# A change to a kernel

A Trainium2 kernel in Tile. Each change is traced through the code before it is run; then its result is given, and at the end why.

## The inputs

From the reference program:

~~~python
D_MODEL = 2048
BATCH = 1
SEQ = 256
DEPTH = 1
CHUNK = 64
LEFT_CHUNKS = 8
BAND = (LEFT_CHUNKS + 1) * CHUNK
MEM_LEN = 256
A_HEADS = 16
A_HEAD_DIM = 64
A_WIDTH = A_HEADS * A_HEAD_DIM
MAX_REL = 128
B_HEADS = 16
QK_NOPE = 128
QK_ROPE = 64
V_HEAD = 128
Q_LORA = 512
KV_LORA = 512
ROPE_THETA = 10000.0
B_WIDTH = B_HEADS * V_HEAD
Q_BLOCK = 128
X_HEADS = 4
X_HEAD_DIM = D_MODEL // X_HEADS
D_FF = 5504
N_BRANCH = 2
IN_SPLITS = (A_WIDTH, 2 * A_WIDTH, 3 * A_WIDTH, 3 * A_WIDTH + Q_LORA,
             3 * A_WIDTH + Q_LORA + KV_LORA + QK_ROPE)
IN_COLS = 3 * A_WIDTH + Q_LORA + KV_LORA + QK_ROPE + N_BRANCH * D_MODEL
ALPHA = (2.0 * DEPTH) ** 0.25
BETA = (8.0 * DEPTH) ** -0.25
LN_EPS = 1e-5
RMS_EPS = 1e-6
NEG_INF = -1e30
kernel_name = 'hybrid_chunked_mla_macaron_deepnorm'
~~~

The reference program's inputs, by name, type and shape:

~~~text
x: float32 [1, 256, 2048]
mem: float32 [1, 256, 2048]
ffn1_w_in: float32 [1, 2048, 11008]
ffn1_w_out: float32 [1, 5504, 2048]
ln_ffn1_g: float32 [1, 2048]
ln_ffn1_b: float32 [1, 2048]
w_in: float32 [1, 2048, 8256]
gate_bias: float32 [1, 4096]
rel_bias: float32 [1, 16, 257]
q_a_norm: float32 [1, 512]
w_q_b: float32 [1, 512, 3072]
kv_a_norm: float32 [1, 512]
w_kv_b: float32 [1, 512, 4096]
w_o_a: float32 [1, 1024, 2048]
w_o_b: float32 [1, 2048, 2048]
w_out: float32 [1, 2048, 2048]
ln_mix_g: float32 [1, 2048]
ln_mix_b: float32 [1, 2048]
mem_ln_g: float32 [1, 2048]
mem_ln_b: float32 [1, 2048]
w_xq: float32 [1, 2048, 2048]
w_xkv: float32 [1, 2048, 4096]
w_xo: float32 [1, 2048, 2048]
ln_x_g: float32 [1, 2048]
ln_x_b: float32 [1, 2048]
ffn2_w_in: float32 [1, 2048, 11008]
ffn2_w_out: float32 [1, 5504, 2048]
ln_ffn2_g: float32 [1, 2048]
ln_ffn2_b: float32 [1, 2048]
~~~

## The kernel

This version passes the check below. Parts that the changes do not touch are left out, as marked.

~~~python
import math
from contextlib import ExitStack, nullcontext
import concourse.bass as bass
import concourse.tile as tile
from concourse import mybir
from concourse.masks import make_identity
from concourse._compat import with_exitstack
F32 = mybir.dt.float32
F32R = mybir.dt.float32r
I32 = mybir.dt.int32
U16 = mybir.dt.uint16
AF = mybir.ActivationFunctionType
# ... lines 13 to 15 left out
P = 128
S = 256
# ... lines 18 to 29 left out
SUMS_XV = {4: ("H5", 0), 6: ("H5", 1), 2: None}
SUMS_XO = {2: None, 4: ("H2", 0), 6: ("H2", 1)}
# ... lines 32 to 69 left out
class Sums:
    def __init__(self, ap, tags, stage=None):
        self.ap, self.m, self.tags, self.stage = ap, ap.shape[1] // 4, tags, stage
class Kernel:
    def __init__(self, ctx, tc, t, out):
        self.tc, self.nc, self.t, self.out = tc, tc.nc, t, out
        def pool(name, bufs=1, **kw):
            return ctx.enter_context(tc.tile_pool(name=name, bufs=bufs, **kw))
        self.const = pool("const")
        self.wraw = pool("wraw", 3)
        self.whi = pool("whi", UNITS)
        self.wlo = pool("wlo", UNITS)
        self.blocks = pool("blocks")
        self.res = pool("res")
        self.work = pool("work", 4)
        self.small = pool("small", 4)
        self.ps_mm = pool("ps_mm", 4, space=PSUM)
        self.ps_at = pool("ps_at", 4, space=PSUM)
        self.items = []
        self.uid = 0
        self.chain = None
        self.cut = False
    def name(self, s):
        self.uid += 1
        return f"{s}_{self.uid}"
    def block(self, tag, shape=(P, 8, S), dt=F32):
        return self.blocks.tile(list(shape), dt, tag=tag, name=self.name(tag))
# ... lines 97 to 103 stand in the diff
        return self.small.tile([P, n], dt, tag=tag, name=self.name(tag), **({"bufs": bufs} if bufs else {}))
    def mm_tile(self):
        return self.ps_mm.tile([P, 512], F32, tag="mm", name=self.name("mm"))
    def at_tile(self):
        return self.ps_at.tile([P, 512], F32, tag="at", name=self.name("at"))
    def vec(self, name, j):
        return self.vecs[:, VEC[name][0] + j:VEC[name][0] + j + 1]
    def add(self, fn, *weights, held=0, prio=0):
        self.items.append((fn, weights, held, prio))
    def prio(self, offset):
        return self.tc.high_priority(offset=offset) if offset else nullcontext()
    def collect(self, build, *args):
        kept, self.items = self.items, []
        build(*args)
        got, self.items = self.items, kept
        return got
    def weave(self, main, side, prio=SOON):
        for i in range(len(main) + 1):
            for f in side.get(i, ()):
                self.add(f, prio=prio, held=main[i][2] if i < len(main) else 0)
            if i < len(main):
                self.items.append(main[i])
    def run(self):
        queue = [w if isinstance(w, (tuple, Sums)) else (w, None) for _, ws, _, _ in self.items for w in ws]
        ready, nxt, live = [], 0, 0
        def slots(w):
            return 0 if isinstance(w, tuple) and w[1] else 1
        raws, sums = {}, {}
        def fetch(i):
            if i not in raws:
                ap = queue[i].ap if isinstance(queue[i], Sums) else queue[i][0]
                raws[i] = self.raw_tile()
                self.last_load = self.nc.sync.dma_start(raws[i][:, :ap.shape[1]], ap)
            return raws[i]
        def form_sums(i):
            if i < len(queue) and isinstance(queue[i], Sums) and i not in sums:
                raw, home = fetch(i), queue[i].stage
                sums[i] = self.weight_sums(raw, queue[i].m, self.block(home, (P, 2048)) if home else self.raw_tile())
        def load(i):
            w = queue[i]
            raw = fetch(i)
            form_sums(i)
            if isinstance(w, Sums):
                n = 4 * w.m
                got = self.halves(raw[:, w.m:n], *self.unit()), self.halves(
                    sums[i][:, :n], *(self.block(g, (P, 2048), F32R) for g in w.tags))
            else:
                ap, tags = w
                hi, lo = (self.block(g, (P, 2048), F32R) for g in tags[:2]) if tags else self.unit()
                got = self.halves(raw[:, :ap.shape[1]], hi, lo)
            form_sums(i + 1)
            return got
        def early(w):
            return not isinstance(w, Sums) and w[1] is not None and len(w[1]) > 2
        def ahead(need, held):
            if nxt < need:
                return True
# ... lines 161 to 176 stand in the diff
        two = [v.rearrange("p (a m) -> p a m", a=2) for v in (t[:, :2 * m], raw[:, m:3 * m])]
        self.nc.vector.tensor_tensor(two[0], two[1], raw[:, :m].unsqueeze(1).to_broadcast([P, 2, m]), ALU.add)
        for a, b in ((2, 0), (3, 2)):
            self.nc.vector.tensor_tensor(t[:, a * m:a * m + m], t[:, b * m:b * m + m],
                                         raw[:, a * m:a * m + m], ALU.add)
        return t
    def split(self, src, hi, lo):
        self.nc.scalar.copy(hi, src)
        self.nc.vector.tensor_tensor(lo, src, hi.bitcast(F32), ALU.subtract)
    def halves(self, src, hi, lo):
# ... lines 187 to 193 stand in the diff
    def mm_wide(self, ps, w, x, kts=range(KT), c=0):
        n = len(kts)
        hi, lo = ([v[:, c + j * P:c + (j + 1) * P] for j in range(n)] for v in w)
        for j, kt in enumerate(kts):
            self.nc.tensor.matmul(ps, hi[j], x.both(kt), start=(j == 0), stop=False)
        for j, kt in enumerate(kts):
            self.last_mm = self.nc.tensor.matmul(ps[:, :S], lo[j], x.at(0, kt), start=False, stop=(j == n - 1))
    def total(self, ps, out=None, scale=1.0):
        t = self.w1()
        if scale == 1.0:
            self.nc.scalar.copy(t, ps[:, S:])
            self.nc.vector.tensor_tensor(t if out is None else out, t, ps[:, :S], ALU.add)
        else:
            self.nc.scalar.mul(t, ps[:, S:], scale)
            self.nc.vector.scalar_tensor_tensor(t if out is None else out, ps[:, :S], scale, t, ALU.mult, ALU.add)
        return t
    def mm_tok(self, ps, tt, w, x, kts, start, stop, c=0, m=512):
        n = len(kts)
        for wi in range(2):
            for j, kt in enumerate(kts):
                for xi in range(2 - wi):
                    self.last_mm = self.nc.tensor.matmul(
                        ps, x.at(xi, kt)[:, tt * P:(tt + 1) * P], w[wi][:, j * 512 + c:j * 512 + c + m],
                        start=(start and j + wi + xi == 0), stop=(stop and j == n - 1 and wi == 1),
                    )
    def mm_pair(self, ps, w, n, x, kts, first, last):
        for wi in range(2):
            for j, kt in enumerate(kts):
                for tt in range(2):
                    for g in range(2):
                        c = (2 * j + g) * n
                        for xi in range(2 - wi):
                            self.last_mm = self.nc.tensor.matmul(
# ... lines 227 to 229 left out
    def sum_forms(self, x, k, out):
        nc = self.nc
        v, f = self.w2((P, 2, S)), self.w2((P, 4, P))
# ... lines 233 to 237 left out
        if isinstance(out, list):
# ... lines 239 to 255 left out
    def mm_sums(self, ps, qs, w, m, x, forms, k, first, last):
# ... lines 257 to 259 left out
        for v, parts in (
# ... lines 261 to 267 left out
            for wi in range(2):
                for bank, a, c, own in parts:
                    for xi in range(2 - wi):
                        self.last_mm = self.nc.tensor.matmul(
                            bank[:, :m], a[xi], v[wi][:, c * m:(c + 1) * m],
                            start=own and first and wi + xi == 0, stop=own and last and wi == 1)
    def rsqrt(self, v, y, a):
        nc = self.nc
        nc.vector.tensor_scalar(y.bitcast(I32), v.bitcast(I32), -0.5, float(MAGIC), ALU.mult, ALU.add)
        nc.vector.tensor_scalar(v, v, -0.5, None, ALU.mult)
        for _ in range(3):
            if v.shape[1] == 1:
                nc.vector.tensor_scalar(a, y, y, v, ALU.mult, ALU.mult)
                nc.vector.tensor_scalar(y, a, 1.5, y, ALU.add, ALU.mult)
            else:
                nc.vector.tensor_tensor(a, y, y, ALU.mult)
                nc.vector.tensor_tensor(a, a, v, ALU.mult)
                nc.vector.scalar_tensor_tensor(y, a, 1.5, y, ALU.add, ALU.mult)
# ... lines 286 to 289 left out
    def ln_scale(self, st, plain=False):
        nc = self.nc
        mv, v, y, a = (self.sm(k, n, bufs=2) for k, n in (("mv", 2), ("v", 1), ("y", 1), ("a", 1)))
        nc.vector.bn_aggr(mv, st)
        nb = self.sm("nb", 1, bufs=2)
        if plain:
            nc.vector.tensor_scalar(nb, mv[:, 0:1], -1.0, None, ALU.mult)
        nc.vector.tensor_scalar(v, mv[:, 1:2], LN_EPS, None, ALU.add)
        self.rsqrt(v, y, a)
        if not plain:
            self.chain = nc.vector.scalar_tensor_tensor(nb, mv[:, 0:1], -1.0, y, ALU.mult, ALU.mult)
        return mv[:, 0:1], y, nb
    def ln_T(self, h, mr, tt, ln, xT, qs=range(4)):
        nc = self.nc
        mean, r, nb = mr
        for q in qs:
            hs = h[:, q * 512:(q + 1) * 512]
            if q % 2 == 0:
                nc.vector.tensor_scalar(hs, hs, mean, r, ALU.subtract, ALU.mult)
# ... lines 309 to 311 left out
            with self.tc.issue_after(self.last_mm.ins):
# ... lines 313 to 315 left out
            v = self.w2((P, 4, P))
            for j in range(4):
                kt = 4 * q + j
                g, b = self.vec(ln + "_g", kt), self.vec(ln + "_b", kt)
                src = ps[:, j * P:(j + 1) * P]
                if j % 2 == 0:
                    nc.scalar.activation(v[:, j, :], src, AF.Identity, bias=b, scale=g)
                else:
                    nc.vector.tensor_scalar(v[:, j, :], src, g, b, ALU.mult, ALU.add)
            hi, lo = (xT.blk(s, 4 * q, 4)[:, :, tt * P:(tt + 1) * P] for s in (0, 1))
            self.split(v, hi, lo)
    def ln_steps(self, ln, st, x):
        def steps(tt):
            e = {}
            def scale():
                e["mr"] = self.ln_scale(st[tt])
            def quarters(qs):
                def fn():
                    if tt == 0 and qs[0] == 0:
                        x["T"] = self.act(["T0", "T1", "T2", "T3"])
                    self.ln_T(self.h[tt], e["mr"], tt, ln, x["T"], qs)
                return fn
            return [scale], [quarters((0, 1))], [quarters((2, 3))]
        return steps
    def gb_apply(self, i, h, qs=range(4)):
        nc = self.nc
        for q in qs:
            cs = slice(q * 512, (q + 1) * 512)
            g, b = self.w2(), self.w2()
            nc.gpsimd.dma_start(g, self.t["gb"][i, 0:1, cs].to_broadcast([P, 512]))
            nc.gpsimd.dma_start(b, self.t["gb"][i, 1:2, cs].to_broadcast([P, 512]))
            for tt in range(2):
                hs = h[tt][:, cs]
                nc.vector.tensor_tensor(hs, hs, g, ALU.mult)
                nc.vector.tensor_tensor(hs, hs, b, ALU.add)
    def setup(self):
        nc, t = self.nc, self.t
        self.ones = self.w1((P, P))
        nc.vector.memset(self.ones, 1.0)
        nc.scalar.activation(self.sm("first", 1, bufs=1), self.ones[:, 0:1], AF.Silu)
        self.vecs = self.const.tile([P, N_VEC], F32, name="vecs")
        self.rope = self.const.tile([P, 2, S], F32, name="rope")
        self.ident = self.const.tile([P, P], F32, name="ident")
        make_identity(nc, self.ident)
        self.mask = self.const.tile([P, 3 * P], F32, name="mask")
        nc.gpsimd.memset(self.mask, 0.0)
        self.mask_out(self.mask)
        self.krope = self.const.tile([P, 2, S], F32, name="krope")
        nc.gpsimd.memset(self.krope, 0.0)
        self.h = [self.res.tile([P, D], F32, tag=f"h{i}", name=f"h{i}") for i in range(2)]
    def mask_out(self, b):
        for c in (64, 320):
            self.nc.gpsimd.memset(b[0:64, c:c + 64], NEG)
    def start(self):
        nc, t = self.nc, self.t
        xT = self.act(["T0", "T1", "T2", "T3"])
        warm = self.at_tile()
        for _ in range(WARM):
            nc.tensor.matmul(warm[:, :P], self.ones, self.ones, start=True, stop=True)
        ps, qs, fx = self.group_tiles(0), {}, {}
        xr = self.block("H0", (P, KT // 2, S)), self.block("H1", (P, KT // 2, S))
        v = [xr[k // 4][:, k % 4 * 2:k % 4 * 2 + 2, :] for k in range(KT // 2)]
        def x_load(q, k, step=2):
            for i in range(0, 2, step):
                q.dma_start(v[k][:, i:i + step, :], t["xT"][:, 2 * k + i:2 * k + i + step, :])
        x_load(nc.scalar, 0, 1)
        for k in range(KT // 2):
            raw = self.raw_tile()
            src = t["ffn1_w_in"][0, :, k * 2048:(k + 1) * 2048]
            n = (512, 1024, 2048)[min(k, 2)]
            for c in range(0, 2048, n):
                nc.sync.dma_start(raw[:, c:c + n], src[:, c:c + n])
            if k + 1 < KT // 2:
                x_load(nc.sync, k + 1)
            for i in range(0, 2, 1 if k == 0 else 2):
                m = 1 if k == 0 else 2
                hi, lo = (xT.blk(a, 2 * k + i, m) for a in (0, 1))
                if k == 0:
                    nc.vector.tensor_copy(hi, v[k][:, i:i + m, :])
                    nc.vector.tensor_tensor(lo, v[k][:, i:i + m, :], hi.bitcast(F32), ALU.subtract)
                else:
                    self.split(v[k], hi, lo)
            if k in AT_FIRST:
                if not qs:
                    qs.update((a, self.group_tile(1)) for a in range(4))
                self.forms_step(fx, SUMS_IN, k, lambda: xT, False)()
                t4 = self.weight_sums(raw, 512, self.block("H5", (P, 2048)))
                w = self.halves(raw[:, 512:], *self.unit()), self.halves(
                    t4, *(self.block(g, (P, 2048), F32R) for g in SUM_HOME[0]))
                self.mm_sums(ps, qs, w, 512, xT, fx[k], 2 * k, k == AT_FIRST[0], k == AT_FIRST[-1])
                continue
            w = self.unit()
            for c in range(0, 2048, 512 if k == 0 else 1024):
                d = c + (512 if k == 0 else 1024)
                self.split(raw[:, c:d], w[0][:, c:d], w[1][:, c:d])
            self.mm_pair(ps, w, 512, xT, (2 * k, 2 * k + 1), k == 0, k == KT // 2 - 1)
        return xT, (ps, qs, fx)
    def load_rest(self):
        nc, t = self.nc, self.t
        with self.tc.issue_after(self.last_load.ins):
            for tt in range(2):
                nc.sync.dma_start(self.h[tt], t["x"][tt])
            nc.sync.dma_start(self.vecs, t["vecs"])
            nc.sync.dma_start(self.rope, t["rope"])
    def raw_tile(self):
        return self.wraw.tile([P, 2048], F32, tag="raw", name=self.name("raw"))
    def unit(self):
        return (self.whi.tile([P, 2048], F32R, tag="hi", name=self.name("hi")),
                self.wlo.tile([P, 2048], F32R, tag="lo", name=self.name("lo")))
    def ffn(self, tag, xT, st, first=None, steps=None, late=None, before=None, tags=None):
        t = self.t
        f0 = bank = 0
        turn = None
        fx = {}
        for half, nf in enumerate(F_SPLIT):
            hid, fh, homes = Act([]), {}, SUMS_OUT[half]
            end = half == len(F_SPLIT) - 1
            form = lambda c, fh=fh, homes=homes, hid=hid: self.forms_step(fh, homes, c, lambda: hid)
            for g in range(-(-nf // 4)):
                j, n = f0 // 4 + g, min(4, nf - 4 * g)
                qs, ps = {}, {}
                if j == 2 and first is not None:
                    self.add(self.load_rest)
                if j == 0 and first is not None:
                    main, (ps, qs, fx) = [], first
                    self.add(lambda qs=qs: self.shared(qs, 512), prio=SOON)
                elif j == 0 and before:
                    main = self.collect(self.first_group, tag, xT, before, ps, fx)
                else:
                    src = t[tag + "_w_in"][j] if n == 4 else t[tag + "_w_in_r"][0]
                    main = self.collect(self.pair_group, bank, src, n * P, KT, xT, SUMS_IN, fx, ps, qs, None, SUM_HOME + ("H5",))
                self.weave(main, turn or {}, prio=0)
                for c, (home, _) in homes.items():
                    if home == "X1" and c // 2 == g - 1:
                        self.add(form(c))
                hidden, turn = self.hidden(ps, bank, g, n, hid, qs)
                self.add(hidden, prio=SOON)
                if before and 2 <= j < 6:
                    self.add(lambda q=j - 2: self.gb_apply(2, self.h, (q,)), prio=LATE)
                if j == 0 and first is not None:
                    for c in set(SUMS_IN) - set(AT_FIRST):
                        self.add(self.forms_step(fx, SUMS_IN, c, xT, False))
                bank ^= 1
            if end and late:
                self.add(late)
                self.add(lambda: setattr(self, "cut", True))
            def out(hid=hid):
                x = lambda: hid
                src = [t[tag + "_w_out"][g, :, f0 * 1024:(f0 + nf) * 1024] for g in range(2)]
                self.out_pair(bank, src[0], 0, nf, x, homes, fh, half == 0, st if end else None,
                              SUM_HOME + ("H5",) if end else SUM_HOME)
                if end:
                    self.out_proj(tag + "_w_out_r", nf, x, False, st, steps, tags, 2, cut=tags is None)
                else:
                    self.out_pair(bank ^ 1, src[1], 1, nf, x, homes, fh, half == 0, None)
            main = self.collect(out)
# ... lines 472 to 478 stand in the diff
            self.weave(main, side, prio=0)
            turn = None
            f0 += nf
    def out_pair(self, bank, src, g, nk, x, at, fx, scale, st, sums_in=SUM_HOME):
        nc, h = self.nc, self.h
        ps, qs = {}, {}
        def shared():
            for (tt, a), s in qs["add"].items():
                c = (2 * g + a) * 512
                hs = h[tt][:, c:c + 512]
                if scale:
                    nc.vector.scalar_tensor_tensor(hs, hs, ALPHA, s, ALU.mult, ALU.add)
                else:
                    nc.vector.tensor_tensor(hs, hs, s, ALU.add)
        def finish():
            for tt in range(2):
                for a in range(2):
                    self.finish(tt, 2 * g + a, ps[tt, a], scale and not at, st)
        self.pair_group(bank, src, 512, nk, x, at, fx, ps, qs, shared, sums_in)
        self.add(finish)
    def group_tile(self, j):
        return self.at_tile() if j % 2 else self.mm_tile()
    def group_tiles(self, j):
        return {(tt, g): self.group_tile(j) for tt in range(2) for g in range(2)}
    def pair_group(self, bank, src, n, nk, x, at, fx, ps, qs, then=None, sums_in=SUM_HOME):
        steps = -(-nk // 2)
        sums = [c for c in range(steps) if c in at]
        for c in range(steps):
            kts = range(2 * c, min(2 * c + 2, nk))
            ap = src[:, kts[0] * 2 * n:(kts[-1] + 1) * 2 * n]
# ... lines 509 to 524 left out
    def shared(self, qs, n):
        nc = self.nc
        a, b, u, c = (self.w2()[:, :n] for _ in range(4))
        q = [qs[i][:, :n] for i in range(4)]
        nc.scalar.copy(a, q[0])
        nc.scalar.copy(b, q[1])
# ... lines 531 to 555 left out
                        ps[tt, 0] = self.group_tile(0)
                    self.mm_tok(ps[tt, 0], tt, w, xT(), range(4 * g, 4 * g + 4), g == 0, g == 3)
            self.add(fn, t[tag + "_up"][0, :, g * 2048:(g + 1) * 2048])
            if g:
                self.add(self.forms_step(fx, SUMS_IN, tuple(SUMS_IN)[g - 1], xT))
    def hidden(self, ps, j, g, n, hid, qs):
        nc = self.nc
        s, u = {}, {}
        def words(v):
            return v.bitcast(U16)
        def product():
            for tt in range(2):
                if qs:
                    up, s[tt] = (qs["add"][tt, a] for a in range(2))
                    nc.vector.tensor_tensor(s[tt], s[tt], ps[tt, 1][:, :n * P], ALU.add)
                    nc.vector.tensor_tensor(up, up, ps[tt, 0][:, :n * P], ALU.add)
                    nc.scalar.activation(s[tt], s[tt], AF.Silu)
                    nc.vector.scalar_tensor_tensor(s[tt], up, 0.5, s[tt], ALU.mult, ALU.mult)
                    u[tt] = up
                else:
                    s[tt], u[tt] = (self.w2()[:, :n * P] for _ in range(2))
                    nc.scalar.activation(s[tt], ps[tt, 1][:, :n * P], AF.Silu)
                    nc.vector.scalar_tensor_tensor(s[tt], ps[tt, 0][:, :n * P], 0.5, s[tt], ALU.mult, ALU.mult)
                nc.scalar.copy(words(u[tt]).rearrange("p (k c) -> p k c", k=2),
                               words(s[tt]).rearrange("p (c k) -> p k c", k=2))
        def send():
            for tt in range(2):
                nc.sync.dma_start_transpose(words(s[tt]).rearrange("p (b q) -> p b q", q=P), words(u[tt]))
# ... lines 584 to 595 stand in the diff
        if scale:
            nc.vector.scalar_tensor_tensor(hs, hs, ALPHA, ps, ALU.mult, ALU.add)
        else:
            nc.vector.tensor_tensor(hs, hs, ps, ALU.add)
        if st is not None:
            if n == 0:
                st[tt] = self.ln_begin(5 if self.cut and tt else 4)
            self.ln_piece(st[tt], h[tt], n)
    def out_proj(self, wname, nk, x, scale, st, steps=None, tags=None, n0=0, other=False, cut=False):
        nc, t, h = self.nc, self.t, self.h
        groups = [list(range(i, min(i + 4, nk))) for i in range(0, nk, 4)]
        def finish(tt, n, ps):
            with self.prio(SOON if n == 3 and st is not None else 0):
                self.finish(tt, n, ps, scale, st)
        kept = {}
        def part(n, tts, i, ps, tags=None, held=0, keep=False, again=False):
            grp = groups[i]
            def fn(w=None):
                if keep:
                    kept[i] = w
                w = kept.pop(i) if again else w
                if cut and again and i == len(groups) - 1:
                    for a in range(2):
                        p = self.mm_tile()
                        self.mm_tok(p[:, :S], 1, w, x(), grp, True, True, a * S, S)
                        hs = h[1][:, n * 512 + a * S:n * 512 + a * S + S]
                        with self.prio(3 * SOON):
                            nc.vector.tensor_tensor(hs, hs, p[:, :S], ALU.add)
# ... lines 624 to 653 left out
    def softmax(self, s, spans, src=None, scale=1.0):
        nc = self.nc
        src = s if src is None else src
        n = len(spans)
        m, r = self.sm("sm_m", 2), self.sm("sm_r", 2)
        for i, (a, b) in enumerate(spans):
            nc.vector.tensor_reduce(m[:, i:i + 1], src[:, a:b], AX.X, ALU.max)
        nc.vector.tensor_scalar(m, m, -scale, None, ALU.mult)
        for i, (a, b) in enumerate(spans):
            nc.scalar.activation(s[:, a:b], src[:, a:b], AF.Exp, bias=m[:, i:i + 1], scale=scale,
                                 accum_out=r[:, i:i + 1])
        nc.vector.reciprocal(r, r)
        for i, (a, b) in enumerate(spans):
            nc.vector.tensor_scalar(s[:, a:b], s[:, a:b], r[:, i:i + 1], None, ALU.mult)
    def transpose_p(self, s, cols, halves=False):
# ... lines 669 to 671 left out
        if halves:
            pT = [self.w2(dt=F32R) for _ in range(2)]
            self.split(ps, *pT)
            return pT
        pT = self.w2()
        self.nc.scalar.copy(pT[:, :len(cols) * P], ps[:, :len(cols) * P])
        return pT
    def mixer(self, xT, st, steps):
# ... lines 680 to 683 left out
        def val(n, tts, g, ps, tags=None, held=0, keep=False, again=False):
            def fn(w=None):
# ... lines 686 to 692 left out
                if g == 3:
                    if "t" not in va:
                        va["t"] = self.block("H4", (P, 2, 1024))
                    for tt in tts:
                        (nc.vector.tensor_copy if tt else nc.scalar.copy)(
# ... lines 698 to 710 left out
        def load_bias(n):
            if "t" not in bias:
                bias["t"] = self.block("X1", (P, 2, 1024))
            nc.gpsimd.dma_start(bias["t"][:, n % 2, :], t["gate_row"][n:n + 1, :].to_broadcast([P, 1024]))
        def gate(n):
            ps, qs = {}, {}
            def product():
# ... lines 718 to 727 left out
            self.add(product, prio=SOON)
# ... lines 729 to 732 left out
        def lat_scale():
            self.lat = self.block("H5", (P, 2, 2, 512))
            v, y, a = (self.sm(n, 4, bufs=1) for n in ("lv", "ly", "la"))
            for tt in range(2):
                for k in range(2):
                    l = self.lat[:, tt, k, :]
                    nc.vector.tensor_tensor(l, lqs["add"][tt, k], lps[tt, k], ALU.add)
                    nc.scalar.activation(self.w2(), l, AF.Square, accum_out=v[:, 2 * tt + k:2 * tt + k + 1])
            nc.vector.tensor_scalar(v, v, 1.0 / LORA, RMS_EPS, ALU.mult, ALU.add)
            self.rsqrt(v, y, a)
            for tt in range(2):
                for k in range(2):
                    l, r = self.lat[:, tt, k, :], y[:, 2 * tt + k:2 * tt + k + 1]
                    if k:
                        nc.vector.tensor_scalar(l, l, r, None, ALU.mult)
                    else:
                        nc.scalar.mul(l, l, r)
        def lat_turn(k, b):
            def fn():
                if k + b == 0:
                    self.c = self.act(["X0", "X1"])
                ps = self.at_tile()
                for i in range(2):
                    j, p = 2 * b + i, ps[:, i * S:(i + 1) * S]
                    for tt in range(2):
                        nc.tensor.transpose(p[:, tt * P:(tt + 1) * P],
                                            self.lat[:, tt, k, j * P:(j + 1) * P], self.ident)
                    gain = self.vec(("q_a_norm", "kv_a_norm")[k], j)
                    hi, lo = (self.c.at(half, 4 * k + j) for half in (0, 1))
                    with self.prio(SOON):
                        nc.scalar.mul(hi, p, gain)
                        nc.vector.scalar_tensor_tensor(lo, p, gain, hi.bitcast(F32), ALU.mult, ALU.subtract)
            return fn
        self.pair_group(0, t["w_lat"][0], 512, KT, xT, SUMS_IN, fx, lps, lqs, None, SUM_HOME + ("H5",))
        self.add(lat_scale, prio=SOON)
        def swap(dst, src, q=nc.sync):
            for b in range(4):
                q.dma_start(dst[32 * b:32 * b + 32], src[32 * (b ^ 1):32 * (b ^ 1) + 32])
        def kpe(w):
            both = w[0].rearrange("p (k m) -> p k m", k=KT)
            with self.prio(SOON):
                nc.scalar.copy(both[:, :, 64:], w[1].rearrange("p (k m) -> p k m", k=KT)[:, :, 64:].bitcast(F32))
            ps = self.at_tile()
            for kt in range(KT):
                nc.tensor.matmul(ps, both[:, kt, :], xT().both(kt), start=(kt == 0), stop=(kt == KT - 1))
            a, b = self.total(ps), self.w1()
            for j in range(2):
                nc.gpsimd.dma_start(b[64 * j:64 * j + 64], a[64 * (1 - j):64 * (1 - j) + 64])
            nc.vector.tensor_tensor(a, a, b, ALU.add)
            c = self.w1()
            swap(c, a, nc.gpsimd)
            nc.vector.tensor_tensor(a, a, self.rope[:, 0, :], ALU.mult)
            nc.vector.tensor_tensor(c, c, self.rope[:, 1, :], ALU.mult)
            for j in range(2):
                rows = slice(64 * j, 64 * j + 64)
                nc.vector.tensor_tensor(self.krope[rows, j, :], a[rows], c[rows], ALU.add)
        self.add(kpe, t["w_kpe"][0])
        qk, sc, pt = {}, {}, {}
        oA = {}
        def a_proj(i, side=()):
            def one(k):
                def fn(w):
                    ps = self.mm_tile()
                    self.mm_wide(ps, w, xT())
                    qk[i, k] = self.total(ps)
                return fn
            for k in range(2):
                self.add(one(k), t["w_qk"][i, k])
                for f in side[k:k + 1]:
                    self.add(f)
        def scores(parts, spans_q):
            ps = self.at_tile()
            for c0, tt, nk in spans_q:
                for j, (q, k) in enumerate(parts):
                    nc.tensor.matmul(ps[:, c0:c0 + nk], q[:, tt * P:(tt + 1) * P], k[:, :nk],
                                     start=(j == 0), stop=(j == len(parts) - 1))
            return ps
        CAUSAL = ((0, 0, P), (P, 1, S))
        rel = {}
        def load_rel(i):
            if i == 0:
                rel["t"] = self.block("X3", (P, 2, 2, 3 * P))
            if i < A_HEADS // 2:
                b = rel["t"][:, i % 2]
# ... lines 817 to 819 left out
        def a_scores(i):
            def fn():
                load_rel(i + 1)
                for j in range(2):
                    bias = rel["t"][:, i % 2, j, :]
                    rows = slice(64 * j, 64 * j + 64)
                    ps = scores([(qk[i, 0][rows], qk[i, 1][rows])], CAUSAL)
                    s = self.w2()
                    with self.prio(NEAR):
                        nc.vector.scalar_tensor_tensor(s[:, :3 * P], ps[:, :3 * P], 1.0 / math.sqrt(A_DIM), bias,
                                                       ALU.mult, ALU.add)
                        self.softmax(s, SPANS)
                    sc[i, j] = s
            self.add(fn)
        def a_trans(i):
            def fn():
                for j in range(2):
                    pt[i, j] = self.transpose_p(sc.pop((i, j)), (0, P, 2 * P))
            self.add(fn)
        def pv(ps, v, pT):
            nc.tensor.matmul(ps[:, :S], v(0), pT[:, :S], start=True, stop=False)
            nc.tensor.matmul(ps[:, P:S], v(1), pT[:, S:S + P], start=False, stop=True)
        def a_out(i):
            def fn():
                if i == 0:
                    oA["t"] = self.act(["H5", "X2"])
                ps = self.at_tile()
                for j in range(2):
                    c = (2 * i + j) * A_DIM
                    pv(ps[64 * j:64 * j + 64], lambda kt: va["t"][:, kt, c:c + A_DIM], pt.pop((i, j)))
                self.split(ps[:, :S], oA["t"].at(0, i), oA["t"].at(1, i))
            self.add(fn)
        rope_items = []
        for g in range(2):
            def fn(w, g=g):
                if g == 0:
                    self.rt = self.block("T0")
                for j in range(4):
                    ps = self.mm_tile()
                    self.mm_wide(ps, w, self.c, range(4), j * 512)
                    self.total(ps, self.rt[:, 4 * g + j, :])
            def rope_q(g=g):
                if g == 0:
                    self.sw = self.block("T1")
                r, sw = (v[:, 4 * g:4 * g + 4, :] for v in (self.rt, self.sw))
                swap(sw, r)
                for v, k in ((r, 0), (sw, 1)):
                    nc.vector.tensor_tensor(v, v, self.rope[:, k:k + 1, :].to_broadcast([P, 4, S]), ALU.mult)
                nc.vector.tensor_tensor(r, r, sw, ALU.add)
            rope_items.append((fn, (t["w_qr"][g],), 0, 0))
            rope_items.append((rope_q, (), 0, 0))
        self.add(lambda: load_rel(0))
        a_proj(0)
        NA = A_HEADS // 2
        bq, bsc, bpt, bv, oB, kept = {}, {}, {}, {}, {}, {}
        def b_proj(h):
            def vfn(w, g=h // 4):
                if g == 0:
                    bv["t"] = self.block("X3", (P, 2, 2, 512))
                for tt in range(2):
                    ps = self.mm_tile()
                    self.mm_tok(ps, tt, w, self.c, range(4, 8), True, True)
                    (nc.scalar.copy if tt else nc.vector.tensor_copy)(bv["t"][:, g % 2, tt, :], ps)
            if h % 4 == 0:
                self.add(vfn, t["w_v"][h // 4])
            def fn(w=None):
                if h % 2 == 0:
                    kept[h + 1] = w
                else:
                    w = kept.pop(h)
                for k in range(2):
                    ps = self.mm_tile()
                    c = h % 2 * 1024 + k * 512
                    self.mm_wide(ps, w, self.c, range(4 * k, 4 * k + 4), c)
                    bq[h, k] = self.total(ps)
            self.add(fn, *(() if h % 2 else (t["w_nope"][h // 2],)), held=h % 2)
        def b_scores(h, held):
            def fn():
                ps = scores([(bq.pop((h, 0)), bq.pop((h, 1))),
                             (self.rt[:, h // 2, :], self.krope[:, h % 2, :])], CAUSAL)
                s = self.w2()
                with self.prio(NEAR):
                    nc.vector.scalar_tensor_tensor(s[:, :3 * P], ps[:, :3 * P], float((NOPE + ROPE) ** -0.5),
                                                   self.mask, ALU.mult, ALU.add)
# ... lines 904 to 910 left out
        def b_out(h, held):
            def fn():
# ... lines 913 to 916 left out
                self.split(ps[:, :S], oB["t"].at(0, h), oB["t"].at(1, h))
            self.add(fn, held=held)
        for i in range(NA + 1):
# ... lines 920 to 925 left out
            if i == NA - 2:
                self.items += rope_items
# ... lines 928 to 948 left out
        def out_a(g):
            ps = {}
            def done():
                for n in range(2):
                    for tt in range(2):
                        v = gates[2 * g + n][:, tt, 0, :]
                        nc.vector.tensor_tensor(v, v, ps[tt, n], ALU.mult)
            self.pair_group(g, t["w_o_a"][g], 512, 8, lambda: oA["t"], (), None, ps, {})
            self.add(done)
        def out_b(g):
            ps, qs = {}, {}
            def done():
                for n in range(2):
                    v = gates[2 * g + n]
                    for tt in range(2):
                        s = qs["add"][tt, n]
                        nc.vector.tensor_tensor(s, s, ps[tt, n], ALU.add)
                        nc.vector.tensor_tensor(v[:, tt, 1, :], v[:, tt, 1, :], s, ALU.mult)
                    nc.vector.tensor_tensor(v[:, :, 1, :], v[:, :, 1, :], v[:, :, 0, :], ALU.add)
            def turn():
                for n in range(2):
                    mix.blocks += self.act([("X0", "X1", "T0", "X3")[2 * g + n]]).blocks
                    for tt in range(2):
# ... lines 972 to 975 left out
                        hi, lo = (mix.blk(a, 8 * g + 4 * n, 4)[:, :, tt * P:(tt + 1) * P] for a in (0, 1))
                        self.split(p.rearrange("p (j q) -> p j q", j=4), hi, lo)
            self.pair_group(g, t["w_o_b"][g], 512, KT, lambda: oB["t"], AT_YB[g], fb, ps, qs, None,
                            (("H5", "X2"), "X3"))
            self.add(done, prio=SOON)
            return turn
# ... lines 982 to 986 left out
        turn = out_b(0)
        last = []
        main = self.collect(lambda: last.append(out_b(1)))
        self.weave(main, {2: [turn]}, prio=0)
# ... lines 991 to 993 left out
        side = self.mem_norm()
        side[2] = last
        self.weave(self.collect(out), side, prio=0)
    def mem_norm(self):
# ... lines 998 to 1006 left out
        def stat():
            e["diag"] = self.w2((P, 4, P))
            e["ones"] = self.w1((P, P))
            nc.gpsimd.memset(e["ones"], 1.0)
            for tt in range(2):
# ... lines 1012 to 1015 left out
                for k, v in enumerate((mean, r)):
                    nc.vector.tensor_scalar(e["diag"][:, 2 * k + tt, :], self.ident, v, None, ALU.mult)
            e["mT"] = self.act(["H0", "H1", "H2", "H3"])
        def spread():
# ... lines 1020 to 1022 left out
            e["mr"] = self.w2((P, 2, 1, S))
            nc.scalar.copy(e["mr"].rearrange("p a o s -> p (a o s)"), ps)
        def quarter(q):
            def fn():
                v = e["raw"][q // 2][:, q % 2 * 4:q % 2 * 4 + 4, :]
                for k, op in enumerate((ALU.subtract, ALU.mult)):
                    nc.vector.tensor_tensor(v, v, e["mr"][:, k].to_broadcast([P, 4, S]), op)
# ... lines 1030 to 1036 left out
    def mem_kv(self, st, steps):
# ... lines 1038 to 1049 left out
        def val(g):
            ps, qs = {}, {}
            def done():
# ... lines 1053 to 1058 left out
            self.add(done)
# ... lines 1060 to 1067 left out
        form = lambda c: self.forms_step(fx, SUMS_XV, c, x)
        self.weave(self.collect(all_items), {
            0: a[0] + b[0], 2: a[1], 4: a[2], 5: [form(4)], 6: b[1], 7: [form(6)], 8: b[2], 10: [form(2)]}, prio=0)
        self.add(lambda: self.gb_apply(1, self.h))
    def cross(self, xT, st, steps):
# ... lines 1073 to 1075 left out
        form = lambda c: self.forms_step(fx, SUMS_XO, c, x)
# ... lines 1077 to 1085 left out
        def scores(h):
            def fn():
                ps = self.at_tile()
                for tt in range(2):
                    for j in range(4):
                        for k, (a, b) in enumerate(PASSES):
                            nc.tensor.matmul(ps[:, tt * S:(tt + 1) * S], q[h].at(a, j)[:, tt * P:(tt + 1) * P],
                                             e["k"].at(b, 4 * h + j), start=(j + k == 0), stop=(j == 3 and k == 2))
                s = self.w2()
                with self.prio(NEAR):
                    self.softmax(s, ((0, S), (S, 2 * S)), src=ps,
# ... lines 1097 to 1102 left out
        def trans(h):
            self.add(lambda: pt.__setitem__(h, self.transpose_p(sc.pop(h), (0, S, P, S + P), True)))
        def out(h):
            def fn():
# ... lines 1107 to 1109 left out
                for j in range(4):
                    ps = self.at_tile()
                    for kt in range(2):
                        for k, (a, b) in enumerate(PASSES):
                            nc.tensor.matmul(ps[:, :S], v[h][:, a, kt, j * P:(j + 1) * P],
                                             pt[h][b][:, kt * S:(kt + 1) * S],
                                             start=(kt + k == 0), stop=(kt == 1 and k == 2))
                    self.split(ps[:, :S], o["t"].at(0, 4 * h + j), o["t"].at(1, 4 * h + j))
# ... lines 1118 to 1133 left out
        self.weave(self.collect(all_items), {1: [form(2)], 2: last + [form(4)], 4: [form(6)]}, prio=0)
    def final_steps(self, st):
        nc, t, h = self.nc, self.t, self.h
        e = {}
        def load():
            e["gb"] = [self.block(f"T{j}", (P, D)) for j in range(2)]
            for j in range(2):
                nc.gpsimd.dma_start(e["gb"][j], t["gb"][3, j:j + 1, :].to_broadcast([P, D]))
        def steps(tt):
            def fn():
                mean, r, nm = self.ln_scale(st[tt], bool(tt))
                g, b = e["gb"]
                for q in (3, 0, 1, 2):
                    cs = slice(q * 512, (q + 1) * 512)
                    hs = h[tt][:, cs]
                    if tt and q < 3:
                        nc.scalar.activation(hs, hs, AF.Identity, bias=nm)
                        nc.gpsimd.tensor_tensor(hs, hs, g[:, cs], ALU.mult)
                    else:
                        nc.vector.scalar_tensor_tensor(hs, hs, mean, g[:, cs], ALU.subtract, ALU.mult)
                    n = 256 if tt and q == 2 else 512
                    for c in range(q * 512, q * 512 + 512, n):
                        hs = h[tt][:, c:c + n]
                        nc.vector.scalar_tensor_tensor(hs, hs, r, b[:, c:c + n], ALU.mult, ALU.add)
# ... lines 1158 to 1180 left out
def _feat(w):
    k, n = w.shape
    return w.reshape(k // P, P, n // P, P).transpose(2, 1, 0, 3).reshape(n // P, P, k)
def _tok(w):
    k, n = w.shape
    return w.reshape(k // P, P, n // 512, 512).transpose(2, 1, 0, 3).reshape(n // 512, P, k // P * 512)
def _pairs(u, g, n, turned):
    import numpy as np
    k, c = u.shape
    w = np.stack([m.reshape(k // P, P, c // n, n) for m in (u, g)])
    for j in range(c // n):
        for i in turned[j]:
            w[:, 2 * i:2 * i + 2, :, j] = w[::-1, 2 * i:2 * i + 2, :, j].copy()
    return w.transpose(3, 2, 1, 0, 4).reshape(c // n, P, k // P * 2 * n)
def _halves(w):
    w = w.reshape(w.shape[0], -1, 2, 512)
    return [w[:, :, i].reshape(w.shape[0], -1) for i in (0, 1)]
def _cols(v):
    return v.reshape(-1, P).T
def _layout(i):
# ... lines 1201 to 1205 left out
    r["xT"] = x.T.reshape(KT, P, S).transpose(1, 0, 2)
    r["mem"] = mem.reshape(2, P, D)
    r["memT"] = mem.T.reshape(KT, P, S).transpose(1, 0, 2)
# ... lines 1209 to 1248 left out
    p, k = np.arange(P)[:, None], np.arange(S)[None, :]
# ... lines 1250 to 1254 left out
    ang = (np.arange(S, dtype=np.float32)[:, None] * inv[None, :].astype(np.float32)).T
    cos, sin = np.cos(ang), np.sin(ang)
    r["rope"] = np.stack([np.tile(cos, (4, 1)), np.tile(np.concatenate([-sin, sin], 0), (2, 1))], 1).astype(np.float32)
    return {k: np.ascontiguousarray(v) for k, v in r.items()}
def kernel(**inputs):
# ... lines 1260 to 1264 left out
    t = {
        k: nc.dram_tensor(k, v.shape, mybir.dt.from_np(v.dtype), kind="ExternalInput").ap()
        for k, v in arrays.items()
    }
    out = nc.dram_tensor("out", (1, S, D), F32, kind="ExternalOutput").ap()
# ... lines 1270 to 1273 left out
~~~

## The check

Each version is built for the chip and then run in the instruction-level simulator with its race detector on. The run must end, and the outputs must be finite and agree with the reference within bounds. A version can fail by a data race, a semaphore race, a deadlock, NaN or inf, wrong values, a read of memory that it has not written, or a refusal by the build. The simulator fills memory that was never written with NaN and refuses most reads of bytes that still belong to an earlier tile. Tile gives a tile its slot at its first write; tiles of one tag take their slots in the order in which the code first writes them, while other ready work may be reordered; a deadlock over slots is found when the kernel is built. The race detector takes semaphore waits and drains, with what follows from them, as order. Queue order serves between TensorE's matmuls and transposes, except in the row-tile case below; on another engine it does not order a compute instruction's write after an earlier compute instruction's read, whatever the distance. It also counts as data races, when nothing orders them, two engines on one PSUM bank and 32-partition quadrant, reads included; two matmuls from different row tiles of one tiling mode into one bank and quadrant; and two Pool instructions in which different Q7 cores both read or both write the same 16 partitions, the cores being counted from each operand's start partition. A wait on an engine's compute instruction covers its earlier compute instructions. Most reads of SBUF or PSUM bytes last written under another tensor's name are refused, padding included.

## Change 1, to the kernel above

~~~diff
--- before.py
+++ after.py
@@ -97,7 +97,7 @@
     def act(self, tags):
         return Act([self.block(g, (P, 4, 2, S), F32R) for g in tags])
     def w2(self, shape=(P, 512), dt=F32):
-        return self.work.tile(list(shape), dt, tag="w2", bufs=5, name=self.name("w2"))
+        return self.work.tile(list(shape), dt, tag="w2", bufs=6, name=self.name("w2"))
     def w1(self, shape=(P, S), dt=F32):
         return self.work.tile(list(shape), dt, tag="w1", bufs=6, name=self.name("w1"))
     def sm(self, tag, n, dt=F32, bufs=None):
@@ -161,16 +161,18 @@
             n = sum(not early(w) for w in queue[need:nxt])
             return (nxt < need + 5 and (early(queue[nxt]) or n < 2)
                     and held + live + slots(queue[nxt]) <= UNITS)
-        done = 0
+        done, highs = 0, []
         for fn, ws, held, prio in self.items:
             need = done + len(ws)
             while nxt < len(queue) and ahead(need, held):
                 live += slots(queue[nxt])
                 ready.append(load(nxt))
+                highs.append(self.last_hi)
                 nxt += 1
             got = [ready.pop(0) for _ in ws]
             live -= sum(slots(queue[done + i]) for i in range(len(ws)))
             done = need
+            self.next_hi = highs[min(done, nxt - 1)] if highs else None
             with self.prio(prio):
                 fn(*got)
     def weight_sums(self, raw, m, t):
@@ -187,7 +189,7 @@
         n = src.shape[1]
         for c in range(0, n, 1024):
             d = min(c + 1024, n)
-            self.nc.scalar.copy(hi[:, c:d], src[:, c:d])
+            self.last_hi = self.nc.scalar.copy(hi[:, c:d], src[:, c:d])
         with self.tc.issue_after(self.chain.ins) if self.chain is not None else nullcontext():
             self.nc.vector.tensor_tensor(lo[:, :n], src, hi[:, :n].bitcast(F32), ALU.subtract)
         return hi, lo
@@ -472,7 +474,7 @@
             side = dict(turn)
             for c, (home, k) in homes.items():
                 if home == "X0":
-                    side[4 + 2 * k] = [form(c)]
+                    side[4 + 2 * k] = side.get(4 + 2 * k, []) + [form(c)]
             if not end:
                 for i in range(2):
                     side[len(main) - 3 + i] = [self.forms_step(fx, SUMS_IN, tuple(SUMS_IN)[i], xT)]
@@ -584,12 +586,12 @@
         def turn():
             hid.blocks += self.act([f"H{g}"]).blocks
             for tt in range(2):
-                with self.tc.issue_after(self.last_mm.ins):
+                with self.tc.issue_after(self.next_hi.ins):
                     nc.scalar.copy(words(u[tt]).rearrange("p (c k) -> p k c", k=2),
                                    words(s[tt]).rearrange("p (k c) -> p k c", k=2))
                 hi, lo = (hid.blk(a, 4 * g, n)[:, :, tt * P:(tt + 1) * P] for a in (0, 1))
                 self.split(u[tt].rearrange("p (i q) -> p i q", i=n), hi, lo)
-        return product, {1: [send], 5: [turn]}
+        return product, {1: [send], 6: [turn]}
     def finish(self, tt, n, ps, scale, st):
         nc, h = self.nc, self.h
         hs = h[tt][:, n * 512:(n + 1) * 512]
~~~

### Trace

1. The diff, in order.
 - `w2`: `bufs` goes from 5 to 6, tag `w2` in pool `work`, tiles of 512 fp32 columns.
 - `run`: a list `highs` records `self.last_hi` per loaded weight, and `self.next_hi` picks entry `min(done, nxt - 1)`.
 - `halves`: the ScalarE copy into `hi` is kept as `self.last_hi`.
 - `ffn`: `side[4 + 2 * k]` is appended to instead of overwritten.
 - `hidden`: `turn` hangs its copy behind `self.next_hi` instead of `self.last_mm`, and moves from side index 5 to 6.

2. Does `self.next_hi` exist when `turn` reads it? `highs` grows by one with each `ready.append(load(nxt))`, in step with `nxt`, so `len(highs) == nxt`. At the first weighted item `done` is 0 before and 1 after. If two are loaded, index `min(1, 1)` is the next weight. If only one is loaded, index `min(1, 0)` is the current one. In the middle, done = 20 and nxt = 22 give entry 20. At the end of the queue done = nxt = N gives N - 1. The index is never out of range. `load` reaches `halves` in both arms, so `last_hi` is fresh each time. The first `turn` is woven into a main list of weighted groups, after at least one load. This closes.

3. Can the new edge close a cycle? The entry is an instruction already traced when `turn` runs, and both it and the dependent `nc.scalar.copy` are on ScalarE. For a plain weight without tags the hi copy needs a raw tile loaded and a `whi` slot. That slot is released by matmuls of weights popped earlier, given `held + live + slots(queue[nxt]) <= UNITS`; a forced load at `nxt < need` likewise follows earlier consumers. The edge points backwards in the code, so it makes no cycle by itself. The data dependencies of `turn` are tracked apart from it: the transposing DMA into `s[tt]` is followed by a tracked read. No ordering is lost by dropping `last_mm`, which was TensorE and carried no data here.

4. Does side index 6 exist in each main list? An input group has KT = 16, hence `steps = 8`, at least indices 0 to 7, and `weave` also visits `len(main)`. Index 6 is met. The output list covers about half of 43 hidden tiles, about 11 steps for the first pair alone. The last hidden block, for nf near 22, is g = 5, first used by k-tiles from 20, which is step 10. The order in which sum steps stand inside `pair_group` is in left-out lines. On the printed ones the turn at 6 precedes that use.

5. Does the collision at index 6 lose the turn? `side = dict(turn)` now holds keys 1 and 6. For home X0 with k = 1 the key is 6. The old assignment would have replaced `[turn]`. The new line gives `[turn, form(c)]`, so the blocks exist before the form reads them. The k = 0 form stays at 4, ahead of the turn as before. The later writes at `len(main) - 3 + i` lie far above 6. The collision is closed by `side.get(4 + 2 * k, []) + [form(c)]`.

6. Does the longer life of s and u starve tag `w2`? After `shared`, four tiles (`s` and `up` for both token halves) live until the turn. A form takes two (`v`, `f`), making 6. `gb_apply` takes `g` and `b`, also 6. Both fit the 6 slots. If the next group's `shared` is placed before index 6, at least two of its four tiles must wait for the turn's release. The turn itself takes no new `w2` slot, so other ready work can still serve it. The placement is in the left-out part of `pair_group`, and no fault is shown there.

7. What does the sixth `w2` slot cost? One slot is 512 * 4 = 2,048 bytes per partition. The sum, per partition:
 - `blocks`: the printed tags are H0 to H5, T0 to T3 and X0 to X3, 14 in all. Each is used at 8,192 bytes somewhere (`act` tiles of 4*2*256 fp32; H4 and X1 at 2*1024; X3 at 2*2*512), making 114,688.
 - `wraw`: 3 * 8,192 = 24,576.
 - `res`: 2 * 8,192 = 16,384.
 - `w1`: 6 * 1,024 = 6,144.
 - `const` without `vecs`: rope 2,048, ident 512, mask 1,536, krope 2,048, together 6,144.
 - `w2`: 5 slots 10,240 before, 6 slots 12,288 after.
 - Before, without weights' halves, `vecs` and `small`: 178,176. After: 180,224.

8. How large are `whi` and `wlo`? `UNITS` is in a left-out line. `ahead` prefetches a unit weight only while `held + live + 1 <= UNITS`. With 1 no unit weight could ever be fetched beside a live one, so `need + 5` and `n < 2` would be idle for those weights. At least 2 is implied. Each unit costs 16,384 bytes over both pools. With 2 the totals are 210,944 before and 212,992 after.

9. What is the limit? The Trainium skill's SBUF page gives 224 KiB active less 16 KiB of DMA-descriptor scratch, about 208 KiB = 212,992 bytes. The kernel issues `nc.gpsimd.dma_start`, so that scratch is in use. Before the change about 1,900 bytes remain for `vecs` and `small`. The `small` tags `sm_m`, `sm_r` (4 slots each), `mv`, `v`, `y`, `a`, `nb` (2 each), `lv`, `ly`, `la`, `first` and the statistics come to roughly 1 KiB if each is padded to 32 bytes. `vecs` with over 100 gain and bias columns is about 0.5 KiB. That fits before. After the change the large tiles alone reach 212,992, and `vecs` plus `small` have no byte left. UNITS = 3 would put even the earlier version at 227,328, above the limit, so 2 is the consistent value.

10. Could the space come from elsewhere? No hunk shrinks a pool or a tag. The construction of the core object is left out, and a smaller scratch set there would change the limit. Nothing printed shows one.

11. Weighing. The new scheduling edge, the merged side list and the turn's move all close. The sixth `w2` slot brings the sum to the limit before `vecs` and `small` are counted. That would be met at the build, on every schedule and before any run. The uncertainty is in the unseen `UNITS` and scratch size. The forecast is a refusal for lack of SBUF space.

Verdict before the run: the build refuses it (chance of passing: 42 in 100).

### Result

The version was refused by the build.

~~~text
ValueError: Not enough space for pool "work" with 18 kb per partition, max_allocated=0 in MemoryType.SB. There was 17.3125 kb per partition left
  Pool allocated at kernel.py:77
  line 1273, in kernel: kernel_body(tc, t, out)
~~~

## Trying a fix

Steps 7 and 9 found the SBUF shortage: pool "work" asks 18 kb (six `w2` of 2 KiB, six `w1` of 1 KiB) where 17.3125 kb remain, and `small` still follows. Two fewer `w1` slots return exactly the 2 KiB that the sixth `w2` took.

~~~diff
--- before.py
+++ after.py
@@ -100,5 +100,5 @@
         return self.work.tile(list(shape), dt, tag="w2", bufs=6, name=self.name("w2"))
     def w1(self, shape=(P, S), dt=F32):
-        return self.work.tile(list(shape), dt, tag="w1", bufs=6, name=self.name("w1"))
+        return self.work.tile(list(shape), dt, tag="w1", bufs=4, name=self.name("w1"))
     def sm(self, tag, n, dt=F32, bufs=None):
         return self.small.tile([P, n], dt, tag=tag, name=self.name(tag), **({"bufs": bufs} if bufs else {}))
~~~

`work` becomes 12 + 4 = 16 kb, its size before the change, so 1.3125 kb stay for `small`, which fitted then. The new risk is a deadlock over `w1`. In printed lines `kpe` takes three, and two head pairs of `qk` or `bq` hold four; their consumers, the score matmuls, take no `w1`, so a waiting `total` can be served. Left-out users of `w1`, and a fault hidden in the moved `turn`, remain possible. Chance of passing: 77 in 100.

The patched version passed the check.

The run confirms that `work` and `small` now fit and that four `w1` slots build without a deadlock, left-out users included; the patched version was not run on a chip. The patch cures the fault for the check and adds no written ordering. It gives up two `w1` slots, and with them room for results to overlap. Putting `w2` back to five would free the same bytes but drop part of the change; that was not tried.

## Why change 1 failed

The deciding rule is the builder's, taken from its message: a pool must fit whole, all slots of all its tags, in the space left per partition when it is placed. The Trainium skill's SBUF page gives the total, 224 KiB less 16 KiB of scratch. Before the change five `w2` slots kept `work` at 16 KiB, which fitted and left room for `small`.

On a chip. The build refuses this version, so no program exists and nothing reaches a chip.

The trace in hindsight. The forecast was right, and steps 7 to 9 decided it by the real cause.

Step 8 inferred `UNITS` from a left-out line, and step 9 estimated `vecs` and `small`. The message bears out the total: without `work`, the trace's tiles leave 18,432 bytes of 208 KiB, and 17,728 were reported. The 704 between them are mostly what `vecs` would take. That match also makes another scratch size, the doubt of step 10, unlikely.

Steps 4 and 6 rested on left-out lines. The patched version keeps the turn at index 6 and the six `w2` slots, and it passes, so their doubts did not bite there.

To carry over. When a change adds a slot to a tag in a nearly full SBUF, add up every pool in bytes against 208 KiB, counting constants and the pools placed later. Here one 2,048-byte slot overran the space by 704 bytes.
